# A change to a kernel

A Trainium2 kernel in raw Bass. Each change is traced through the code before it is run; then its result is given, and at the end why.

## The inputs

From the reference program:

~~~python
D_MODEL = 1024
BATCH = 1
SEQ = 512
DEPTH = 1
HEAD_DIM = 64
N_ATTN_HEADS = 8
ATTN_WIDTH = N_ATTN_HEADS * HEAD_DIM
N_RWKV_HEADS = 8
RWKV_WIDTH = N_RWKV_HEADS * HEAD_DIM
MIX_WIDTH = ATTN_WIDTH + RWKV_WIDTH
RWKV_DECAY_LORA = 32
RWKV_AAA_LORA = 32
RWKV_GATE_LORA = 96
RWKV_SHIFT_WIDTH = 3 * RWKV_WIDTH + RWKV_DECAY_LORA + RWKV_AAA_LORA + RWKV_GATE_LORA
IN_PROJ_WIDTH = 3 * ATTN_WIDTH + RWKV_SHIFT_WIDTH
RWKV_DECAY_SCALE = math.exp(-0.5)
RWKV_GN_EPS = HEAD_DIM * 1e-5
MOBA_BLOCK = 256
MOBA_TOPK = 3
MOBA_QCHUNK = 32
N_EXPERTS = 32
TOP_K = 4
D_EXPERT = D_MODEL
SWIGLU_LIMIT = 7.0
SWIGLU_ALPHA = 1.702
MOE_BLOCK = 256
NORM_EPS = 1e-6
NEG_INF = -1e30
kernel_name = "hymba_moba_rwkv7_gptoss_moe_block"
_drawn_inputs = setup_inputs
def setup_inputs(seed: int = 0) -> dict:
    key = jax.random.key(seed)
    ks = jax.random.split(key, 32)
    L, D, E, F = DEPTH, D_MODEL, N_EXPERTS, D_EXPERT
    nrm = lambda k, shape, s: jax.random.normal(k, shape, jnp.float32) * s
    return {
        "x": nrm(ks[0], (BATCH, SEQ, D), 1.0),
        "norm_mix_g": 1.0 + nrm(ks[1], (L, D), 0.05),
        "w_in": nrm(ks[2], (L, D, IN_PROJ_WIDTH), D ** -0.5),
        "attn_norm_g": 1.0 + nrm(ks[3], (L, ATTN_WIDTH), 0.05),
        "rwkv_mu": jax.random.uniform(ks[4], (L, RWKV_SHIFT_WIDTH), jnp.float32),
        "rwkv_w0": nrm(ks[5], (L, RWKV_WIDTH), 0.5),
        "rwkv_w2": nrm(ks[6], (L, RWKV_DECAY_LORA, RWKV_WIDTH), 0.1),
        "rwkv_a0": nrm(ks[7], (L, RWKV_WIDTH), 0.1),
        "rwkv_a2": nrm(ks[8], (L, RWKV_AAA_LORA, RWKV_WIDTH), 0.1),
        "rwkv_g2": nrm(ks[9], (L, RWKV_GATE_LORA, RWKV_WIDTH), RWKV_GATE_LORA ** -0.5),
        "rwkv_k_k": 0.85 + nrm(ks[10], (L, RWKV_WIDTH), 0.05),
        "rwkv_k_a": 1.0 + nrm(ks[11], (L, RWKV_WIDTH), 0.05),
        "rwkv_r_k": nrm(ks[12], (L, N_RWKV_HEADS, HEAD_DIM), 0.1),
        "rwkv_ln_g": 1.0 + nrm(ks[13], (L, RWKV_WIDTH), 0.05),
        "rwkv_ln_b": nrm(ks[14], (L, RWKV_WIDTH), 0.01),
        "w_out": nrm(ks[15], (L, MIX_WIDTH, D), MIX_WIDTH ** -0.5),
        "norm_ffn_g": 1.0 + nrm(ks[16], (L, D), 0.05),
        "w_router": nrm(ks[17], (L, D, E), D ** -0.5),
        "b_router": nrm(ks[18], (L, E), 0.01),
        "moe_w_gate": nrm(ks[19], (L, E, D, F), D ** -0.5),
        "moe_b_gate": nrm(ks[20], (L, E, F), 0.01),
        "moe_w_up": nrm(ks[21], (L, E, D, F), D ** -0.5),
        "moe_b_up": nrm(ks[22], (L, E, F), 0.01),
        "moe_w_down": nrm(ks[23], (L, E, F, D), F ** -0.5),
        "moe_b_down": nrm(ks[24], (L, E, D), 0.01),
        "norm_final_g": 1.0 + nrm(ks[25], (D,), 0.05),
    }
def setup_inputs(seed=0):
    import zlib
    import numpy as np
    out = dict(_drawn_inputs(seed))
    spreads = {}
    factors = {'rwkv_k_k': 15.085,
     'rwkv_ln_b': 5.495,
     'b_router': 2.725,
     'moe_b_gate': 8.0,
     'moe_b_up': 22.06,
     'moe_b_down': 8.0}
    for name, (base, spread) in spreads.items():
        noise = np.random.default_rng([zlib.crc32(name.encode()), seed]).standard_normal(out[name].shape)
        drawn = base * np.exp(spread * noise) if base else spread * noise
        out[name] = __import__('jax').numpy.asarray(drawn.astype(out[name].dtype))
    for name, factor in factors.items():
        out[name] = (out[name] * factor).astype(out[name].dtype)
    return out
~~~

## The kernel

This version passes the check below. Parts that the changes do not touch are left out, as marked.

~~~python
import math
from contextlib import ExitStack
import concourse.bass as bass
from concourse import mybir
def hymba_block(nc, t_in, out):
    F32, F32R, BF16 = mybir.dt.float32, mybir.dt.float32r, mybir.dt.bfloat16
    I32, U32 = mybir.dt.int32, mybir.dt.uint32
    ALU = mybir.AluOpType
    ACT = mybir.ActivationFunctionType
    AXX = mybir.AxisListType.X
    ds = bass.ds
    P = 128
    D, SEQ, HD = 1024, 512, 64
    TT = SEQ // P
    KT = D // P
    HP = 4
    CH = 64
# ... lines 18 to 30 left out
    NBT = NB + 2
    MU, W0, A0, KK_, KA_, RK_, LNG, LNB, ATG = 0, 14, 18, 22, 26, 30, 34, 38, 42
# ... lines 33 to 42 left out
    with ctx:
        pair = [ctx.enter_context(nc.psum_tensor(f"banks{2 * i}_{2 * i + 1}", [P, 1024], F32)) for i in range(4)]
        bank = [pair[i // 2][:, (i % 2) * 512:(i % 2) * 512 + 512] for i in range(8)]
        H = sb("residual", [P, TT, D])
# ... lines 47 to 71 left out
        par = sb("params", [P, 48], scope=pre)
# ... lines 73 to 75 left out
        w2a2 = sb("w2_a2", [64, 512], scope=pre)
# ... lines 77 to 82 left out
        n_k_k = sb("minus_k_k", [P, HP], scope=pre)
# ... lines 84 to 91 left out
        KX = sb("k_shifted", [P, HP, 512], scope=pre)
        VX = sb("v_shifted", [P, HP, 512], scope=pre)
        XL = sb("lora_shifted", [P, 2, 512], scope=pre)
# ... lines 95 to 97 left out
        QT = sb("qT", [P, HP, 512], scope=q_scope)
        KTT = sb("kT", [P, HP, 512], scope=q_scope)
# ... lines 100 to 109 left out
        SIG = sb("decay_sigmoid", [P, HP, 8, CH + 1], scope=a_scope)
        T4 = SIG[:, :, :, :].rearrange("p h c t -> p (h c t)")[:, 0:2048].rearrange("p (h t) -> p h t", h=HP)
        AV = sb("a_vec", [P, HP, 512], scope=a_scope)
        TL = sb("tanh_lora", [32, 512], scope=a_scope)
# ... lines 114 to 117 left out
        PR, SC, PRT = (H[:, k, :].rearrange("p (j k) -> p j k", j=2) for k in range(3))
# ... lines 119 to 122 left out
        KKN = sb("minus_kk", [P, HP, 512], scope=r_scope)
        BV = sb("b_vec", [P, HP, 512], scope=r_scope)
# ... lines 125 to 218 left out
        YG = [[raw2[:, 4 * tt + k, :] for k in range(TOPK)] for tt in range(3)] + \
# ... lines 220 to 224 left out
        def S(name):
            if name not in sems:
                sems[name] = ctx.enter_context(nc.semaphore(name))
            return sems[name]
        class Chain:
            def __init__(self, eng, name):
                self.eng, self.sem, self.base, self.n = eng, S(name), 0, 0
            def link(self, ins):
                self.n += 1
                ins.then_inc(self.sem, 1)
                self.eng.wait_ge(self.sem, self.base + self.n)
        hi_done, lo_done, w_used = S("hi_done"), S("lo_done"), S("weights_used")
        class Ring:
            def __init__(self, raw_, hi_, lo_, nraw, nhl, start, before, per=1):
                self.raw, self.hi, self.lo, self.nraw, self.nhl = raw_, hi_, lo_, nraw, nhl
                self.per = per
                self.landed = [S(f"weights_in_{i}") for i in range(nraw // per)]
                self.start = start
                self.before = before
            def load(self, sp, n, k, src, view=None):
                if not isinstance(n, int) or n >= self.start + self.nraw:
                    sp.wait_ge(lo_done, n - (self.nraw - self.per))
                at = k % self.nraw
                dst = self.raw[:, at:at + self.per, :].rearrange("p c n -> p (c n)")
                sp.dma_start(dst if view is None else view(dst), src).then_inc(self.landed[at // self.per], 16)
            def make_hi(self, act, n, k, turn, width=C):
                at = k % self.nraw // self.per
                act.wait_ge(self.landed[at], 16 * (turn + 1 + self.before[at]))
                if not isinstance(n, int) or n >= self.start + self.nhl:
                    act.wait_ge(w_used, n - (self.nhl - 1))
                act.activation(self.hi[:, k % self.nhl, 0:width], self.raw[:, k % self.nraw, 0:width], ACT.Copy)\
                    .then_inc(hi_done, 1)
            def make_lo(self, dve, n, k, width=C):
                dve.wait_ge(hi_done, n + 1)
                dve.tensor_tensor(self.lo[:, k % self.nhl, 0:width], self.raw[:, k % self.nraw, 0:width],
                                  self.hi[:, k % self.nhl, 0:width].bitcast(F32), ALU.subtract).then_inc(lo_done, 1)
        ring = Ring(raw, whi, wlo, NRAW, NHL, 0, [0] * NRAW)
        PAIR = 2
        xring = Ring(raw2, whi2, wlo2, NRAW2, NHL2, MOE0, [len(range(i, MOE0, NRAW)) for i in range(NRAW2 // PAIR)], PAIR)
# ... lines 264 to 270 stand in the diff
        UNITS = 4 * TT
        HALVES = 2 * (IN_CH - ATT0)
        def in_width(n):
            return 4 * 160 if CHUNKS[n][0] == LORA else C
        def ends_group(n):
            return n < IN_CH and CHUNKS[n][1] == (1 if CHUNKS[n][0] == LORA else 3)
        def mu_column(g, c):
            return 12 + c if g == LORA else 4 * (g - 3) + c
        def shifted(g, c):
            return XL[0:(64, 96)[c], c, :] if g == LORA else (RX, KX, VX)[g - 3][:, c, :]
        def in_bank(g, c):
            return bank[c][0:(64, 96)[c], :] if g == LORA else bank[c]
        def shifts_before(g):
            return EVICTED[g] - 4
        def parts_before(g):
            return {2: 0, LORA: 3, 4: 4, 5: 7, 3: 10}[g]
        UP0 = 16
        def base_of(i):
            return i * PER + (MOE0 + UP0 - PER)
        def slot_turn(i, k):
            return i * (PER // NRAW2) + ((UP0 + k) // NRAW2 - PER // NRAW2)
        def hi_range(act, a, b):
            for n in range(a, b):
                ring.make_hi(act, n, n, n // NRAW, in_width(n) if n < IN_CH else C)
        def lo_range(dve, a, b):
            for n in range(a, b):
                ring.make_lo(dve, n, n, in_width(n) if n < IN_CH else C)
        def three(pe, o, wh, wl, xh, xl, start, stop, w_moving, preset=False):
# ... lines 299 to 324 left out
        def _(sp):
# ... lines 326 to 346 left out
            for row, name in ((W0, "rwkv_w0"), (A0, "rwkv_a0"), (KK_, "rwkv_k_k"), (KA_, "rwkv_k_a"),
# ... lines 348 to 350 left out
            param(w2a2[0:32, :], t_in["rwkv_w2"][0])
            param(w2a2[32:64, :], t_in["rwkv_a2"][0])
# ... lines 353 to 431 left out
        def _(pool):
# ... lines 433 to 494 left out
            pool.memset(SIG[:, :, :, 0:1], 0.0).then_inc(S("sig_zero"), 1)
# ... lines 496 to 498 left out
            for h in range(HP):
                pool.wait_ge(S("key_factor"), h + 1)
                pool.wait_ge(S("kk_ok"), h + 1)
                ch.link(pool.tensor_tensor(KX[:, h, :], KX[:, h, :], T1[:, h, :], ALU.mult))
            RKP = par[:, RK_:RK_ + HP]
            def stage_keys(n):
# ... lines 505 to 507 left out
                pool.tensor_tensor(KSt[:, :, :].rearrange("p h (c t) -> p h c t", t=CH), tile_chunks(KX[:, :, :], n),
# ... lines 509 to 517 left out
            def stage_bonus(n):
                if n >= 1:
                    pool.wait_ge(S("bonus_ps"), n)
                ch.link(pool.tensor_tensor(BP[:, :, :], tiles(RX[:, :, :], n), tiles(KX[:, :, :], n), ALU.mult))
# ... lines 522 to 605 left out
        def split_hi(act, dst, ready, done):
            act.wait_ge(*ready)
            for b in range(2):
                ins = act.activation(dst[:, 4 * b:4 * b + 4, :].rearrange("p k t -> p (k t)"), bank[6 + b], ACT.Copy)
            ins.then_inc(done, 1)
# ... lines 611 to 629 left out
        def up_bias(act, i):
# ... lines 631 to 633 left out
            act.activation(pair[1][:, :], BU[:, :], ACT.Identity, bias=onesf[:, 0:1]).then_inc(S("up_bias"), 1)
# ... lines 635 to 651 left out
        def _(act):
            act.dma_start(g_mix[:, :], t_in["norm_mix_g"][0].rearrange("(p k) -> p k", k=KT)).then_inc(S("g_mix_in"), 16)
            for tt in range(TT):
                unused = (RX, KX)[tt // 2][:, 2 * (tt % 2):2 * (tt % 2) + 2, :].rearrange("p a t -> p (a t)")
# ... lines 656 to 669 left out
            for c in range(4):
                ins = act.activation(QT[:, c, :], bank[c], ACT.Copy, scale=HD ** -0.5)
            ins.then_inc(S("qv_out"), 1)
            hi_range(act, 8, SLOT0 + 3)
            def evict(n, c):
                g = CHUNKS[n][0]
                if c == (1 if g == LORA else 3):
                    act.wait_ge(w_used, n + 1)
                else:
                    act.wait_ge(S("group_ps"), parts_before(g) + c + 1)
                if g == 2:
                    act.activation(VA[:, c, :], bank[c], ACT.Copy).then_inc(S("qv_out"), 1)
                else:
                    i = mu_column(g, c)
                    rows = in_bank(g, c).shape[0]
                    act.activation(shifted(g, c), in_bank(g, c), ACT.Copy, scale=one_m_mu[0:rows, i:i + 1])\
                        .then_inc(S("unshifted_ok"), 1)
            def probs(u, j):
                nk = (u // 4 + 1) * P
                act.wait_ge(S("scores_ok"), u + 1)
                act.activation(PR[:, j, 0:nk], SC[:, j, 0:nk], ACT.Exp, bias=nmax[:, 2 * u + j:2 * u + j + 1],
                               accum_out=rsum[:, 2 * u + j:2 * u + j + 1]).then_inc(S("probs_ok"), 1)
            def probs_T(v, j):
                nk = (v // 4 + 1) * P
                act.wait_ge(S("probsT_ps"), 2 * v + j + 1)
                if v >= 1:
                    act.wait_ge(S("att_pv"), v)
                act.activation(PRT[:, j, 0:nk], bank[6][:, 0:nk], ACT.Copy).then_inc(S("probsT_ok"), 1)
            def kk_squares(a, b):
                act.wait_ge(S("shifted_ok"), 6)
                for h in range(a, b):
                    act.activation(T4[:, h, :], KX[:, h, :], ACT.Square, scale=n_k_k[:, h:h + 1]).then_inc(S("kk_sq"), 1)
            def norm_rows(n, b):
# ... lines 703 to 717 stand in the diff
                if n >= 1:
                    act.wait_ge(S("ab_tile"), n)
                    act.wait_ge(S("kr_tile"), 2 * n)
                cs = CS[:, :, 2 * n:2 * n + 2, :]
                act.activation(E01[:, :, :, :], cs, ACT.Exp, scale=-DECAY).then_inc(S("exp_ok"), 1)
                act.activation(EI[:, :, :, :], cs[:, :, :, 1:CH + 1], ACT.Exp, scale=DECAY).then_inc(S("exp_ok"), 1)
            def front_rows(n):
                for k, rows in enumerate((Bt, Kt, Vt)):
                    act.wait_ge(S("rows_ps"), 4 * n + k + 2)
                    act.activation(rows[n % 2][:, :, :], heads(FB[k + 1]), ACT.Copy).then_inc(S("bkv_rows"), 1)
            def front_AT(n):
                act.wait_ge(S("products_ps"), 3 * n + 2)
                act.activation(by_pair(AsT[:, n % 2]), two_banks(FB[2], 0), ACT.Copy).then_inc(S("AT_ok"), 1)
            def front_z0(n):
                act.wait_ge(S("z0_ps"), n + 1)
                act.activation(AZ[n % 2][:, :, 1, :], heads(FB[3]), ACT.Copy).then_inc(S("z0_rows"), 1)
            def back_uz(n):
                act.wait_ge(S("uz_ps"), n + 1)
                act.activation(UZ[:, :, 0:4, :].rearrange("p u h d -> p h u d"),
                               bank[IS[0]].rearrange("p (h u d) -> p h u d", h=4, u=2), ACT.Copy).then_inc(S("uz_rows"), 1)
            def back_out(n):
                act.wait_ge(S("out_ps"), n + 1)
                act.activation(RX[:, :, n * P:(n + 1) * P].rearrange("p h (c t) -> p c h t", c=2),
                               pair[FB[0] // 2][:, :].rearrange("p (c x h t) -> p x c h t", c=2, x=2, h=HP)[:, 0],
                               ACT.Copy).then_inc(S("rwkv_out"), 1)
            for n in range(SLOT0, ATT0):
                hi_range(act, n + 3, n + 4)
                if ends_group(n):
                    for c in range(3):
                        evict(n, c)
            for t in range(HALVES):
                n, h = ATT0 + t // 2, t % 2
                ends = ends_group(n)
                wide = CHUNKS[n][0] != LORA
                if 2 <= t <= UNITS + 1:
                    probs_T(t - 2, 1)
                if 1 <= t <= UNITS:
                    probs(t - 1, 1)
                if h == 0:
# ... lines 757 to 763 stand in the diff
                        act.wait_ge(S("shifted_ok"), 2)
                        act.activation(TL[:, :], XL[0:32, 0, :], ACT.Tanh).then_inc(S("lora_in"), 1)
# ... lines 766 to 794 stand in the diff
                    hi_range(act, n + 3, n + 4)
                    if t == 17:
                        norm_rows(0, 4)
# ... lines 798 to 804 stand in the diff
                    probs(t, 0)
            front_z0(0)
            evict(IN_CH - 1, 3)
            hi_range(act, IN_CH + NHL - 1, IN_CH + NHL)
            stage_act(1)
            for n in range(TT):
                if n >= 1:
                    back_out(n - 1)
                if n + 1 < TT:
                    front_rows(n + 1)
                    front_AT(n + 1)
                if n + 2 < TT:
                    stage_act(n + 2)
                back_uz(n)
                if n + 1 < TT:
                    front_z0(n + 1)
            for h in range(HP):
                act.wait_ge(S("gate_ps"), h + 1)
                act.activation(G[:, h, :], bank[h], ACT.Copy).then_inc(S("gate_out"), 1)
            back_out(TT - 1)
            def mix_high(c):
                if c < HP:
                    src = MA[:, c, :]
                else:
                    act.wait_ge(S("gn_normed"), c - HP + 1)
                    src = RX[:, c - HP, :]
                act.activation(mxh[:, c, :], src, ACT.Copy).then_inc(S("mix_hi_ok"), 1)
# ... lines 832 to 852 left out
            def gate_exp(tt):
                act.wait_ge(S("top_ok"), tt + 1)
                act.activation(gates[:, tt, :], top8[:, tt, 0:4], ACT.Exp, bias=ntop[:, tt:tt + 1],
# ... lines 856 to 907 left out
        def split_lo(dve, dst, high, ready, done):
            dve.wait_ge(*ready)
            for b in range(2):
                ins = dve.tensor_tensor(dst[:, 4 * b:4 * b + 4, :].rearrange("p k t -> p (k t)"), bank[6 + b],
                                        high[:, 4 * b:4 * b + 4, :].rearrange("p k t -> p (k t)").bitcast(F32),
                                        ALU.subtract)
            ins.then_inc(done, 1)
# ... lines 915 to 945 left out
        def _(dve):
# ... lines 947 to 970 left out
            ch.link(dve.tensor_copy(par[:, :], bank[7][:, 0:48]))
            dve.tensor_scalar(one_m_mu[:, :], par[:, MU:MU + 14], -1.0, 1.0, ALU.mult, ALU.add)
            dve.tensor_scalar(n_k_k[:, :], par[:, KK_:KK_ + 4], -1.0, None, ALU.mult)
            dve.tensor_scalar(one_m_ka[:, :], par[:, KA_:KA_ + 4], -1.0, 1.0, ALU.mult, ALU.add).then_inc(S("params_ok"), 1)
            lo_range(dve, 4, SLOT0 + 3)
            dve.wait_ge(w_used, SLOT0)
            for c in range(4):
                ins = dve.tensor_copy(KTT[:, c, :], bank[4 + c])
            ins.then_inc(S("group1_out"), 1)
            def shift(n, c):
# ... lines 981 to 983 left out
                dve.scalar_tensor_tensor(x[:, 1:512], o[:, 0:511], par[0:o.shape[0], MU + i:MU + i + 1], x[:, 1:512],
                                         ALU.mult, ALU.add).then_inc(S("shifted_ok"), 1)
            def biased_scores(u):
                nk = (u // 4 + 1) * P
                dve.wait_ge(S("scores_ps"), u + 1)
                for j in range(2):
                    if u >= 1:
                        dve.wait_ge(S("probs_ok"), 2 * u - 1 + j)
                    ins = dve.scalar_tensor_tensor(SC[:, j, 0:nk], dist[:, 512 - nk:512], 2.0 ** -(2 * (u % 4) + j + 1),
                                                   bank[4 + j][:, 0:nk], ALU.mult, ALU.add)
                ch.link(ins)
                dve.reduce_max(nmax[:, 2 * u:2 * u + 2], SC[:, :, 0:nk], AXX, negate=True).then_inc(S("scores_ok"), 1)
            def queries_out(qt):
                dve.wait_ge(S("att_pv"), 4 * (qt + 1))
                if qt >= 2:
                    dve.wait_ge(S("attT_ps"), qt - 1)
                ch.link(dve.reciprocal(rinv[:, 8 * qt:8 * qt + 8], rsum[:, 8 * qt:8 * qt + 8]))
                dve.tensor_tensor(ONS[qt % 2], bank[7].rearrange("p (h d) -> p h d", d=HD),
                                  bc(rinv[:, 8 * qt:8 * qt + 8], [P, 8, HD], 2), ALU.mult).then_inc(S("att_ms"), 1)
            def queries_ms(qt):
                dve.wait_ge(S("att_ms"), 2 * qt + 1)
                ch.link(dve.tensor_tensor(OSQ, ONS[qt % 2], ONS[qt % 2], ALU.mult))
                ch.link(dve.reduce_sum(hss[:, qt, :], OSQ, AXX))
                dve.tensor_scalar(hss[:, qt, :], hss[:, qt, :], 1.0 / HD, EPS, ALU.mult, ALU.add).then_inc(S("att_ms"), 1)
            def queries_scaled(qt):
                dve.wait_ge(S("att_rms"), qt + 1)
                dve.tensor_tensor(ONS[qt % 2], ONS[qt % 2], bc(hrs[:, qt, :], [P, 8, HD], 2), ALU.mult)\
                    .then_inc(S("att_on"), 1)
            def gain(qt, b):
                dve.wait_ge(S("attT_ps"), qt + 1)
                dve.tensor_tensor(MA[:, :, qt * P:(qt + 1) * P], bank[b].rearrange("p (c t) -> p c t", t=P),
                                  bc(par[:, ATG:ATG + 4], [P, 4, P], 2), ALU.mult).then_inc(S("att_gained"), 1)
            dve.wait_ge(S("consts_ok"), 3)
            def inverse_root(y, x, tmp):
                ch.link(dve.reciprocal(y, y))
                ch.link(dve.tensor_tensor(tmp, y, y, ALU.mult))
                ch.link(dve.scalar_tensor_tensor(tmp, tmp, -0.5, x, ALU.mult, ALU.mult))
                ch.link(dve.scalar_tensor_tensor(y, tmp, 1.5, y, ALU.add, ALU.mult))
            def scan(h):
                dve.wait_ge(S("sig_ok"), h + 1)
                return dve.tensor_tensor_scan(CS[:, h, :, :].rearrange("p c t -> p (c t)"), SCM[:, :],
# ... lines 1025 to 1035 stand in the diff
            def m42(m):
                return m.unsqueeze(1).unsqueeze(1).to_broadcast([P, HP, 2, CH])
            def stage_ab(n):
                dve.wait_ge(S("exp_ok"), 2 * n + 2)
                if n >= 2:
                    dve.wait_ge(S("state_written"), 2 * n - 1)
                dve.tensor_copy(DEC[:, n % 2], E01[:, :, :, CH:CH + 1])
                dve.tensor_tensor(ASt[:, :, :].rearrange("p h (c t) -> p h c t", t=CH), tile_chunks(KKN[:, :, :], n),
                                  E01[:, :, :, 0:CH], ALU.mult)
                dve.tensor_tensor(BSt[:, :, :].rearrange("p h (c t) -> p h c t", t=CH), tile_chunks(BV[:, :, :], n),
                                  EI[:, :, :, :], ALU.mult).then_inc(S("ab_tile"), 1)
            def front_a(n):
                dve.wait_ge(S("rows_ps"), 4 * n + 1)
                dve.tensor_copy(AZ[n % 2][:, :, 0, :], heads(FB[0])).then_inc(S("a_rows"), 1)
            def front_X(n):
                dve.wait_ge(S("products_ps"), 3 * n + 1)
                dve.tensor_tensor(by_pair(Xi[:, n % 2]), two_banks(FB[0], 0), m42(lvl[:, 0, :]), ALU.mult)                    .then_inc(S("X_masked"), 1)
                dve.wait_ge(S("AT_ok"), n + 1)
                dve.tensor_tensor(XiT[:, n % 2], AsT[:, n % 2], m8(lvl0T[:, :]), ALU.mult).then_inc(S("X_masked"), 1)
            def front_X_eye(n):
                dve.wait_ge(S("X_masked"), 2 * n + 2)
                for x in (Xi, XiT):
                    dve.tensor_tensor(x[:, n % 2], x[:, n % 2], eye8, ALU.add).then_inc(S("X_ok"), 1)
            def front_TK(n):
                dve.wait_ge(S("products_ps"), 3 * n + 1)
                dve.tensor_tensor(by_pair(TKm[:, :, :]), two_banks(FB[0], 1), m42(mask_su[:, :]), ALU.mult)                    .then_inc(S("TK_ok"), 1)
            def front_RB(n):
                dve.wait_ge(S("products_ps"), 3 * n + 3)
# ... lines 1064 to 1081 left out
                    if l < 5:
                        xi = of_level(Xi[:, n % 2, hs, :], l, 0)
                        dve.tensor_tensor(xi, xi, of_level(heads(IV[g])[:, 0:4, :], l, 0), ALU.add)
                    xt = of_level(XiT[:, n % 2, hs, :], l, 1)
                    dve.tensor_tensor(xt, xt, of_level(heads(IV[g])[:, 4:8, :], l, 1), ALU.add).then_inc(S("inv_ok"), 1)
            def back_uz_rows(n):
                dve.wait_ge(S("uz_ps"), n + 1)
                dve.tensor_copy(UZ[:, :, 4:8, :].rearrange("p u h d -> p h u d"),
                                bank[IS[1]].rearrange("p (h u d) -> p h u d", h=4, u=2)).then_inc(S("uz_rows_b"), 1)
            def back_maps(n):
                both = pair[IV[0] // 2][:, :].rearrange("p (c x h t) -> p x c h t", c=2, x=2, h=HP)
                dve.wait_ge(S("maps_ps"), n + 1)
                dve.tensor_tensor(MTm[:, :, :, :], both[:, 0],
                                  eye_c[:, :].unsqueeze(1).unsqueeze(1).to_broadcast([P, 2, HP, CH]), ALU.add)                    .then_inc(S("map_ok"), 1)
                dve.tensor_tensor(R2[:, :, :].rearrange("p h (c t) -> p c h t", c=2), both[:, 1],
                                  RSt[:, n % 2].rearrange("p h (c t) -> p c h t", c=2), ALU.add).then_inc(S("r2_ok"), 1)
            def state(n, c):
                dve.wait_ge(S("chain_ps"), 2 * n + c + 1)
                dve.tensor_tensor(ST[:, (c + 1) % 2], heads(FB[2 + c])[:, 0:4, :],
                                  DEC[:, n % 2, :, c, :].to_broadcast([P, HP, CH]), ALU.mult)\
                    .then_inc(S("state_written"), 1)
            for n in range(SLOT0, ATT0):
                lo_range(dve, n + 3, n + 4)
            for t in range(HALVES):
                n, h = ATT0 + t // 2, t % 2
                ends = ends_group(n)
                wide = CHUNKS[n][0] != LORA
                if t in (10, 14, 18):
# ... lines 1110 to 1120 stand in the diff
                        queries_scaled((t - 8) // 4)
                    if t == 16:
# ... lines 1123 to 1164 stand in the diff
                level_masks(n, 1)
                if n >= 1:
                    state(n - 1, 0)
                level_adds(n, 1)
                if n >= 1:
                    state(n - 1, 1)
                    if more:
                        stage_ab(n + 1)
                level_masks(n, 2)
                if n == 0:
                    front_RB(0)
                    front_RK(0)
                level_adds(n, 2)
                if n == 0:
                    front_bonus(0)
                    stage_ab(1)
                elif more:
                    front_a(n + 1)
                level_masks(n, 3)
                level_adds(n, 3)
                if n == 0:
                    front_a(1)
                elif more:
                    front_X(n + 1)
                level_masks(n, 4)
                if more and n >= 1:
                    front_X_eye(n + 1)
                level_adds(n, 4)
                if n == 0:
                    front_X(1)
                elif more:
                    front_TK(n + 1)
                level_masks(n, 5)
                if n == 0:
                    front_X_eye(1)
                elif more:
                    front_RB(n + 1)
                level_adds(n, 5)
                if n == 0:
                    front_TK(1)
# ... lines 1205 to 1227 left out
            def gated_bonus(h):
                dve.wait_ge(S("gate_out"), h + 1)
                dve.scalar_tensor_tensor(VX[:, h, :], VX[:, h, :], par[:, LNB + h:LNB + h + 1], G[:, h, :],
# ... lines 1231 to 1243 left out
            for h in range(HP):
                dve.wait_ge(S("norm_bc"), HP + h + 1)
                dve.wait_ge(S("gn_scaled"), h + 1)
                ch.link(dve.scalar_tensor_tensor(RX[:, h, :], RX[:, h, :], par[:, LNG + h:LNG + h + 1], bank[4 + h],
# ... lines 1248 to 1315 left out
            for b in range(4):
                ins = dve.tensor_scalar(nbv[:, b, :], cnt, float(P * b) if b else -1.0, None, ALU.is_gt)
            ch.link(ins)
# ... lines 1319 to 1327 left out
            NP = TT * TOPK
# ... lines 1329 to 1335 left out
            for v in range(3):
                ins = dve.tensor_tensor(rhsv[:, v], dcmp[:, :, :], bc(pair_ids[:, v, :], [P, NP, NBT], 2), ALU.mult)
            ins.then_inc(S("pairs_ok"), 1)
# ... lines 1339 to 1378 left out
            for tt in range(TT):
                dve.wait_ge(S("down_bias_ps"), tt + 1)
                ins = dve.tensor_tensor(H[:, tt, :], H[:, tt, :], pair[(0, 1, 3, 2)[tt]][:, :], ALU.add)
            ch.link(ins)
            dve.wait_ge(S("y_stored"), nb * 16)
            for tt in range(TT + 1):
                if tt < TT:
                    for k in range(TOPK):
                        if k % 2 == 0:
                            dve.wait_ge(S(f"y_pairs_in{tt}{k // 2}"), 16 if tt < 3 else 32)
                        ins = dve.scalar_tensor_tensor(H[:, tt, :], YG[tt][k], gates[:, tt, k:k + 1], H[:, tt, :],
                                                       ALU.mult, ALU.add)
                        if k < TOPK - 1:
                            ch.link(ins)
                    ins.then_inc(S("combined"), 1)
# ... lines 1394 to 1402 left out
        def _(pe):
# ... lines 1404 to 1432 left out
            def bank_free(g, c):
                if g == 2:
                    pe.wait_ge(S("qv_out"), 1)
                elif g == LORA or (g == 4 and c >= 2):
                    pe.wait_ge(S("qv_out"), c + 2)
                elif g == 4:
# ... lines 1439 to 1441 left out
            def in_part(n, part):
# ... lines 1443 to 1463 left out
                elif ends_group(n) and (g != LORA or part == 1):
# ... lines 1465 to 1478 left out
            def values(w):
                qt = w // 4
                pe.wait_ge(S("probsT_ok"), 2 * w + 2)
                if w == 0:
                    pe.wait_ge(S("qv_out"), 5)
                elif w % 4 == 0:
# ... lines 1485 to 1491 left out
                                         VA[:, c, h * HD:(h + 1) * HD], start=c == 0, stop=c == qt)
                last.then_inc(S("att_pv"), 1)
            def probs_flip(v, j):
                pe.wait_ge(S("probs_ok"), 2 * v + j + 1)
                if v or j:
                    pe.wait_ge(S("probsT_ok"), 2 * v + j)
                for c in range(v // 4 + 1):
                    last = flip(bank[6][:, c * P:(c + 1) * P], PR[:, j, c * P:(c + 1) * P])
                last.then_inc(S("probsT_ps"), 1)
            def att_flip(qt, b):
                pe.wait_ge(S("att_on"), qt + 1)
                if qt < 3:
                    pe.wait_ge(S("att_ms"), 2 * qt + 3)
                else:
                    pe.wait_ge(S("att_gained"), 3)
                on = ONS[qt % 2].rearrange("p h d -> p (h d)")
                for c in range(4):
                    last = flip(bank[b][:, c * P:(c + 1) * P], on[:, c * P:(c + 1) * P])
                last.then_inc(S("attT_ps"), 1)
            def norm_sums(sq, b, at=0):
                for h in range(HP):
                    for tt in range(TT):
                        last = pe.matmul(bank[b][:, at + 8 * tt + 2 * h:at + 8 * tt + 2 * h + 2], sq[:, h, tt * P:(tt + 1) * P],
                                         head_ones[:, 0:P:HD], start=True, stop=True)
                last.then_inc(S("norm_ps"), 1)
            def norm_flip(n, b):
                pe.wait_ge(S("norm_inv"), n + 1)
# ... lines 1519 to 1546 stand in the diff
            def cols(k, n=CH):
                return slice(n * k, n * k + n)
            def rows_of(n, which=range(4)):
                if 0 in which:
                    pe.wait_ge(S("ab_tile"), n + 1)
                    if n == 1:
                        pe.wait_ge(S("RK_ok"), 1)
                    if n >= 1:
                        pe.wait_ge(S("bonus_ok"), n)
                        pe.wait_ge(S("z0_rows"), n)
                    if n >= 2:
                        pe.wait_ge(S("rwkv_out"), n)
                        pe.wait_ge(S("state_written"), 2 * n - 1)
                for b, t in enumerate((ASt[:, :, :], BSt[:, :, :], KSt[:, :, :], tiles(VX[:, :, :], n))):
                    if b not in which:
                        continue
                    if n == 0:
                        if b < 2:
                            pe.wait_ge(S("sig_ok"), 2 * HP)
                            pe.wait_ge(S("kk_ok"), HP)
                        elif b == 2:
                            pe.wait_ge(S("probsT_ok"), 2 * UNITS)
                        else:
                            pe.wait_ge(S("att_gained"), TT)
                            pe.wait_ge(S("shifted_ok"), 10)
                    if b == 2:
                        pe.wait_ge(S("kr_tile"), 2 * n + 1)
                    for h in range(HP):
# ... lines 1575 to 1687 left out
                pe.wait_ge(S("map_ok"), n + 1)
                pe.wait_ge(S("r2_ok"), n + 1)
                pe.wait_ge(S("state_written"), 2 * n + c + 1)
                for h in range(HP):
                    for j in range(2):
                        last = pe.matmul(bank[FB[2 + c]][half(j), cols(h)], MTm[half(j), c, h, :], ST[half(j), c, h, :],
                                         start=False, stop=True, skip_group_check=True)
                last.then_inc(S("chain_ps"), 1)
                for h in range(HP):
                    for j in range(2):
                        last = pe.matmul(bank[FB[c]][half(j), cols(h)], ST[half(j), c, h, :],
                                         R2[half(j), h, half(c)], start=False, stop=True, skip_group_check=True)
                if c == 1:
                    last.then_inc(S("out_ps"), 1)
            for n in range(SLOT0, ATT0):
                pe.wait_ge(lo_done, n + 1)
                for part in range(4):
                    in_part(n, part)
            for t in range(HALVES):
                n, h = ATT0 + t // 2, t % 2
                if h == 0:
                    pe.wait_ge(lo_done, n + 1)
                if t in (10, 14, 18):
                    att_flip((t - 10) // 4, 7)
                if t < UNITS:
                    scores(t)
                if t == 16:
                    pe.wait_ge(S("scores_ok"), UNITS)
# ... lines 1716 to 1740 stand in the diff
                in_part(n, 2 * h)
                if 1 <= t <= UNITS:
                    probs_flip(t - 1, 0)
                if 2 <= t <= UNITS + 1:
                    values(t - 2)
# ... lines 1746 to 1758 stand in the diff
            for n in range(TT):
                more = n + 1 < TT
                level_step(n, 1)
                if n >= 1:
                    chain(n - 1, 0)
                level_inv(n, 1)
                if n >= 1:
                    chain(n - 1, 1)
                level_step(n, 2)
                if n == 0:
                    front_K(0)
                level_inv(n, 2)
                if n == 0:
                    front_bonus(0)
                elif more:
                    rows_of(n + 1)
                level_step(n, 3)
                level_inv(n, 3)
                if n == 0:
                    rows_of(1)
                elif more:
                    front_A(n + 1)
                    front_AT(n + 1)
                level_step(n, 4)
                level_inv(n, 4)
                if n == 0:
                    front_A(1)
                    front_AT(1)
# ... lines 1787 to 1797 left out
            def gate(h):
                pe.matmul(bank[h], g2[:, h * P:(h + 1) * P], XL[0:96, 1, :], start=True, stop=True)\
# ... lines 1800 to 1832 left out
            for h in range(HP):
                norm_spread(1, h, 4 + h)
# ... lines 1835 to 1841 left out
            def out_tile(tt):
                for f in range(2):
                    for c in range(HP, OUT_CH):
# ... lines 1845 to 1850 left out
                        elif c == OUT_CH - 1:
# ... lines 1852 to 1885 left out
            NP = TT * TOPK
# ... lines 1887 to 1991 left out
~~~

## The check

Each version is built for the chip and then run in the instruction-level simulator with its race detector on. The run must end, and the outputs must be finite and agree with the reference within bounds. A version can fail by a data race, a semaphore race, a deadlock, NaN or inf, wrong values, a read of memory that it has not written, or a refusal by the build. The simulator fills memory that was never written with NaN and refuses most reads of bytes that still belong to an earlier tile.

## Change 1, to the kernel above

~~~diff
--- before.py
+++ after.py
@@ -264,7 +264,8 @@
         LORA = 6
         IN_GROUPS = (0, 1, 2, LORA, 4, 5, 3)
         CHUNKS = [(g, q) for g in IN_GROUPS for q in range(2 if g == LORA else 4)]
-        A_BANKS = (5, 5, 4, 5)
+        D_BANKS = (5, 5, 4, 5)
+        K_BANKS = (4, 6, 4, 6)
         EVICTED = {2: 0, LORA: 4, 4: 6, 5: 10, 3: 14}
         SLOT0 = 8
         ATT0 = 12
@@ -703,15 +704,15 @@
                 act.wait_ge(S("normT_ps"), n + 1)
                 act.activation((NRT0, NRT1)[n][:, :], bank[b][0:8, :], ACT.Copy).then_inc(S("normT_ok"), 1)
             def decay_sigmoid(h):
-                act.wait_ge(S("lora_ps"), h + 1)
-                act.activation(SIG[:, h, :, 1:CH + 1], bank[5].rearrange("p (c t) -> p c t", t=CH), ACT.Sigmoid,
+                act.wait_ge(S("lora_ps"), HP + h + 1)
+                act.activation(SIG[:, h, :, 1:CH + 1], bank[D_BANKS[h]].rearrange("p (c t) -> p c t", t=CH), ACT.Sigmoid,
                                bias=par[:, W0 + h:W0 + h + 1]).then_inc(S("sig_ok"), 1)
             def a_sigmoid(h):
-                act.wait_ge(S("lora_ps"), HP + h + 1)
-                act.activation(AV[:, h, :], bank[A_BANKS[h]], ACT.Sigmoid, bias=par[:, A0 + h:A0 + h + 1])\
+                act.wait_ge(S("lora_ps"), h + 1)
+                act.activation(AV[:, h, :], bank[5], ACT.Sigmoid, bias=par[:, A0 + h:A0 + h + 1])\
                     .then_inc(S("sig_ok"), 1)
             def key_factor(h):
-                act.wait_ge(S("sig_ok"), HP + h + 1)
+                act.wait_ge(S("sig_ok"), h + 1)
                 act.activation(T1[:, h, :], AV[:, h, :], ACT.Identity, scale=par[:, KA_ + h:KA_ + h + 1],
                                bias=one_m_ka[:, h:h + 1]).then_inc(S("key_factor"), 1)
             def stage_act(n):
@@ -757,7 +758,8 @@
                     if ends_group(n - 1):
                         evict(n - 1, 3 if CHUNKS[n - 1][0] != LORA else 1)
                     if t == 18:
-                        decay_sigmoid(1)
+                        a_sigmoid(1)
+                        key_factor(0)
                     if ends and wide:
                         evict(n, 0)
                     if t == 8:
@@ -766,29 +768,26 @@
                     if t == 14:
                         kk_squares(2, HP)
                     if t == 18:
-                        decay_sigmoid(2)
+                        a_sigmoid(2)
+                        key_factor(1)
                     if t == 20:
-                        key_factor(0)
-                        a_sigmoid(1)
-                        a_sigmoid(2)
-                        a_sigmoid(3)
                         for k in range(1, HP):
-                            key_factor(k)
+                            decay_sigmoid(k)
                         act.activation(XL[0:96, 1, :], XL[0:96, 1, :], ACT.Sigmoid).then_inc(S("rwkv_out"), 1)
-                    if t == 22:
+                    if t == 24:
                         front_rows(0)
-                    if t == 24:
+                    if t == 26:
                         front_AT(0)
                 else:
                     if t == 17:
-                        act.wait_ge(S("sig_zero"), 1)
-                        decay_sigmoid(0)
+                        a_sigmoid(0)
                     if ends:
                         evict(n, 1 if wide else 0)
                     if t == 13:
                         kk_squares(0, 2)
                     if t == 19:
-                        decay_sigmoid(3)
+                        a_sigmoid(3)
+                        key_factor(2)
                     if t == 21:
                         act.wait_ge(S("scans_ok"), 1)
                         stage_act(0)
@@ -798,7 +797,9 @@
                     if ends and wide:
                         evict(n, 2)
                     if t == 19:
-                        a_sigmoid(0)
+                        act.wait_ge(S("sig_zero"), 1)
+                        decay_sigmoid(0)
+                        key_factor(3)
                 if 1 <= t <= UNITS:
                     probs_T(t - 1, 0)
                 if t < UNITS:
@@ -1025,11 +1026,11 @@
                                               SIG[:, h, :, :].rearrange("p c t -> p (c t)"), 0.0, ALU.mult, ALU.add)
             def minus_kk(h):
                 dve.wait_ge(S("norm_bc"), h + 1)
-                dve.scalar_tensor_tensor(KKN[:, h, :], KX[:, h, :], n_k_k[:, h:h + 1], bank[4], ALU.mult, ALU.mult)\
+                dve.scalar_tensor_tensor(KKN[:, h, :], KX[:, h, :], n_k_k[:, h:h + 1], bank[K_BANKS[h]], ALU.mult, ALU.mult)\
                     .then_inc(S("kk_ok"), 1)
             def b_vec(h):
                 dve.wait_ge(S("kk_ok"), h + 1)
-                dve.wait_ge(S("sig_ok"), HP + h + 1)
+                dve.wait_ge(S("sig_ok"), h + 1)
                 return dve.scalar_tensor_tensor(BV[:, h, :], KKN[:, h, :], -1.0, AV[:, h, :], ALU.mult, ALU.mult)
             def m8(m, n=8):
                 return bc(m, [P, n, CH], 1)
@@ -1110,11 +1111,15 @@
                     gain((t - 10) // 4, 7)
                 if t < UNITS:
                     biased_scores(t)
+                if t == 18:
+                    minus_kk(0)
                 if h == 0:
                     if ends_group(n - 1) and CHUNKS[n - 1][0] != 2:
                         shift(n - 1, 3 if CHUNKS[n - 1][0] != LORA else 1)
                     if ends and wide:
                         shift(n, 0)
+                    if t == 18:
+                        minus_kk(1)
                     if t in (6, 10, 14, 18):
                         queries_ms((t - 6) // 4)
                     if t in (8, 12, 16):
@@ -1123,42 +1128,37 @@
                         dve.wait_ge(S("norm_ps"), 1)
                         dve.tensor_scalar(NV[:, :], bank[4][:, 384:384 + 8 * TT], 1e-24, None, ALU.max)\
                             .then_inc(S("norm_in"), 1)
-                    if t == 18:
-                        scan(1)
-                        minus_kk(0)
                     if t == 20:
-                        b_vec(0)
-                        minus_kk(3)
-                        b_vec(1)
+                        b_vec(2)
+                        ch.link(b_vec(3))
+                        for k in range(HP):
+                            ins = scan(k)
+                        ins.then_inc(S("scans_ok"), 1)
                     if t == 22:
                         stage_ab(0)
+                    if t == 24:
                         front_a(0)
-                    if t == 24:
+                    if t == 26:
                         front_X(0)
+                        front_TK(0)
+                        front_X_eye(0)
                 else:
                     if ends:
                         shift(n, 1 if wide else 0)
                     if t == 19:
-                        scan(2)
-                        minus_kk(1)
+                        minus_kk(2)
+                        b_vec(0)
                     if t == 21:
-                        b_vec(2)
-                        ch.link(b_vec(3))
                         gain(3, 7)
                     lo_range(dve, n + 3, n + 4)
                     if ends and wide:
                         shift(n, 2)
                     if t in (5, 9, 13, 17):
                         queries_out((t - 5) // 4)
-                    if t == 17:
-                        scan(0)
                     if t == 19:
-                        minus_kk(2)
-                        scan(3).then_inc(S("scans_ok"), 1)
+                        minus_kk(3)
+                        b_vec(1)
                         queries_scaled(3)
-                    if t == 25:
-                        front_X_eye(0)
-                        front_TK(0)
             shift(IN_CH - 1, 3)
             for n in range(TT):
                 more = n + 1 < TT
@@ -1519,28 +1519,30 @@
                 for tt in range(TT):
                     last = flip(bank[b][0:8, tt * P:(tt + 1) * P], NR[:, 8 * tt:8 * tt + 8])
                 last.then_inc(S("normT_ps"), 1)
-            def norm_spread(n, h, b=4):
+            def norm_spread(n, h, b):
                 if n == 0:
                     if h == 0:
                         pe.wait_ge(S("normT_ok"), 1)
+                    elif h == 1:
+                        pe.wait_ge(S("probsT_ok"), 2 * UNITS)
                     else:
-                        pe.wait_ge(S("kk_ok"), h)
+                        pe.wait_ge(S("kk_ok"), h - 1)
                 pe.matmul(bank[b], sel_T[:, h * P:(h + 1) * P], (NRT0, NRT1)[n][:, :], start=True, stop=True)\
                     .then_inc(S("norm_bc"), 1)
             def lora_decay(h):
+                if D_BANKS[h] == 4:
+                    pe.wait_ge(S("kk_ok"), 3)
+                else:
+                    pe.wait_ge(S("sig_ok"), HP + (0, 1, 0, 2)[h])
+                pe.matmul(bank[D_BANKS[h]], w2a2[0:32, h * P:(h + 1) * P], TL[:, :], start=True, stop=True)\
+                    .then_inc(S("lora_ps"), 1)
+            def lora_a(h):
                 if h == 0:
                     pe.wait_ge(S("lora_in"), 1)
                     pe.wait_ge(S("scores_ok"), UNITS)
                 else:
                     pe.wait_ge(S("sig_ok"), h)
-                pe.matmul(bank[5], w2a2[0:32, h * P:(h + 1) * P], TL[:, :], start=True, stop=True)\
-                    .then_inc(S("lora_ps"), 1)
-            def lora_a(h):
-                if A_BANKS[h] == 4:
-                    pe.wait_ge(S("kk_ok"), HP)
-                else:
-                    pe.wait_ge(S("sig_ok"), HP + (0, 1, 0, 2)[h])
-                pe.matmul(bank[A_BANKS[h]], w2a2[32:64, h * P:(h + 1) * P], XL[32:64, 0, :], start=True, stop=True)\
+                pe.matmul(bank[5], w2a2[32:64, h * P:(h + 1) * P], XL[32:64, 0, :], start=True, stop=True)\
                     .then_inc(S("lora_ps"), 1)
             def half(j):
                 return slice(64 * j, 64 * j + 64)
@@ -1716,25 +1718,25 @@
                     pe.wait_ge(S("kk_sq"), HP)
                     norm_sums(T4, 4, 384)
                 if t == 17:
-                    lora_decay(0)
+                    lora_a(0)
                 if t == 18:
+                    lora_a(1)
+                    norm_spread(0, 0, 4)
+                if t == 19:
+                    lora_a(3)
+                    norm_spread(0, 2, 4)
+                if t == 20:
                     lora_decay(1)
-                    norm_spread(0, 0)
-                if t == 19:
-                    lora_decay(3)
-                    norm_spread(0, 2)
-                if t == 20:
-                    lora_a(1)
-                    lora_a(2)
+                    lora_decay(2)
                 if t == 21:
                     att_flip(3, 7)
-                if t == 22:
+                if t == 23:
                     rows_of(0, (0, 1))
-                if t == 23:
+                if t == 24:
                     rows_of(0, (2, 3))
-                if t == 24:
+                if t == 25:
                     front_A(0)
-                if t == 25:
+                if t == 26:
                     front_AT(0)
                 if t == 27:
                     front_Z(0)
@@ -1746,13 +1748,13 @@
                 if t == 17:
                     norm_flip(0, 4)
                 if t == 18:
-                    lora_decay(2)
-                    norm_spread(0, 1)
+                    lora_a(2)
+                    norm_spread(0, 1, 6)
                 if t == 19:
-                    lora_a(0)
-                    norm_spread(0, 3)
+                    lora_decay(0)
+                    norm_spread(0, 3, 6)
                 if t == 20:
-                    lora_a(3)
+                    lora_decay(3)
                 in_part(n, 2 * h + 1)
                 if 1 <= t <= UNITS:
                     probs_flip(t - 1, 1)
~~~

### Trace

1. Hunks in diff order.
 - Constants: `A_BANKS` becomes `D_BANKS = (5, 5, 4, 5)`; `K_BANKS = (4, 6, 4, 6)` is added.
 - ACT helpers: `decay_sigmoid(h)` waits `lora_ps` HP+h+1 and reads `bank[D_BANKS[h]]`; `a_sigmoid(h)` waits `lora_ps` h+1 and reads bank 5; `key_factor(h)` waits `sig_ok` h+1.
 - ACT loop, t = 17 to 26: the a sigmoids come first and the decay sigmoids after; `front_rows(0)` and `front_AT(0)` move two halves later.
 - DVE helpers: `minus_kk` reads `K_BANKS[h]`; `b_vec` waits `sig_ok` h+1.
 - DVE loop: `minus_kk`, `b_vec`, the four scans, `stage_ab(0)` and the front steps move.
 - PE helpers: `norm_spread` takes a bank; `lora_decay` and `lora_a` swap waits and banks.
 - PE loop: the lora, spread, rows and front calls move.

2. `lora_ps` order. PE issues `lora_a(0)` at t=17; a1 and then a2 at t=18; a3 and then d0 at t=19; d1, d2 and d3 at t=20. Matmuls complete in program order by the Trainium skill's TensorE page, so the counts are a0..a3 = 1..4 and d0..d3 = 5..8. `a_sigmoid(h)` at h+1 and `decay_sigmoid(h)` at 4+h+1 match.

3. Does bank 5 get overwritten before it is read? `lora_a(0)` waits `scores_ok` UNITS, and `lora_a(h)` waits `sig_ok` h, the previous a sigmoid. ACT issues a0 (t=17), a1, a2 (t=18), a3, d0 (t=19), d1, d2, d3 (t=20), so `sig_ok` 1..4 are the a's and 5..8 the decays. `lora_decay(0)` waits 4+0 = 4, a3 read. `lora_decay(1)` waits 5, d0 read. `lora_decay(3)` waits 4+2 = 6, d1 read. Bank 5 is closed by these counts.

4. Banks 4 and 6. `norm_spread(0,0,4)` waits `normT_ok`, so ACT has copied the flip out of bank 4. `norm_spread(0,1,6)` waits `probsT_ok` 32; the last such increment is `probs_T(15,1)` at ACT t=17, so bank 6's reader is finished. Spread 2 into bank 4 waits `kk_ok` 1, `minus_kk(0)` done; spread 3 into bank 6 waits `kk_ok` 2, `minus_kk(1)` done. `lora_decay(2)` into bank 4 waits `kk_ok` 3, `minus_kk(2)` done. DVE issues kk 0, 1, 2, 3 in that order, so the counts name the right heads. Both banks close.

5. Could PE and DVE stop each other at t=18 to 19? DVE `minus_kk(0)` needs spread 0, which PE issues after `lora_a(1)` (needs `sig_ok` 1, from ACT t=17). Spread 1 follows `lora_a(2)`, needing `sig_ok` 2 from ACT t=18. PE at t=19 needs `sig_ok` 3 and `kk_ok` 1, then `sig_ok` 4 from ACT t=19, which needs `lora_ps` 4, already issued. ACT d0 needs `lora_ps` 5, issued right after. No cycle is found among the printed waits.

6. `key_factor(k)` and `b_vec(k)` read `AV[:, k]`, written by `a_sigmoid(k)`. With the new order that is `sig_ok` k+1, and both waits were changed to it. `key_factor(0)` follows a1, so its own wait names a0. `b_vec(0)` at DVE t=19 waits `kk_ok` 1 and `sig_ok` 1. These close.

7. Who else waits on `sig_ok`? `rows_of(0, ...)` waits 2*HP = 8, all eight, which is order-independent and covers bank 5 and bank 4 for its reuse. The remaining reader is `scan`:
 `def scan(h): dve.wait_ge(S("sig_ok"), h + 1)`
 followed by `tensor_tensor_scan(CS[:, h...], SCM, SIG[:, h, :, :]...)`. The diff's DVE hunk starts at the `SIG[...]` line of this statement as context, so the wait above it is unaltered. Formerly `sig_ok` h+1 meant `decay_sigmoid(h)`. Now it means `a_sigmoid(h)`. Does another wait restore the order?

8. By hand at DVE t=20 (n=22, h=0). Before the scans:
 - `shift(21, 3)`, since chunk 21 ends group 5. Its waiting lines are left out; at most it follows ACT's `evict(21, 3)`, which sits at the head of ACT's t=20 work. That comes after d0 (t=19) but before `for k in range(1, HP): decay_sigmoid(k)`.
 - `b_vec(2)`: `kk_ok` 3, `sig_ok` 3.
 - `ch.link(b_vec(3))`: `kk_ok` 4, `sig_ok` 4, then the DVE's own chain count.
 - `scan(0..3)`: `sig_ok` 1, 2, 3, 4, all already met.
 `kk_ok` 4 comes from the DVE itself and `sig_ok` 4 is a3. No printed wait reaches 6, 7 or 8, the increments of d1, d2 and d3.

9. What do the unordered accesses touch? ACT writes `SIG[:, 1, :, 1:65]`, then heads 2 and 3, each after a PE matmul at t=20; DVE reads the same bytes in `scan(1)` to `scan(3)`. The Trainium skill's architecture page says that engines run in parallel and synchronise only through semaphores. Position within t=20 on two queues is therefore no order. The scan could read what `T4`, an alias of the first 2048 of 2080 elements per partition, left there. Could the ACT side be forced earlier by PE? `lora_decay(1)` waits only `sig_ok` 5, and nothing holds DVE back for it. Head 0 is at best covered by the left-out wait in `shift`; heads 1 to 3 are not covered in any case.

10. Does the later chain hide it? `scans_ok` is raised after scan 3, and ACT's `stage_act(0)` at t=21 waits on it, which orders CS after the scans but not the scans after the sigmoids. The old code raised it with scan 3 under a wait that then named d3.

11. The rest briefly. `front_rows(0)`, `front_AT(0)` and the DVE front steps move later beside their PE producers at t=23 to 26. `decay_sigmoid(0)` still has the `sig_zero` wait before it, so the zero column precedes ACT's first decay sigmoid write in SIG. Memory growth is none.

12. Weighing: the bank moves and swapped counts hold, but `scan` keeps a wait that now names another sigmoid. The unordered read and write of SIG heads 1 to 3 exists on every schedule, whichever side arrives first. Stale values or an unwritten tail of SIG are consequences of the same missing order. The forecast is a data race on SIG between ACT's decay sigmoids and DVE's scans.

Verdict before the run: it fails with a data race (chance of passing: 3 in 100).

### Result

The version failed with a data race.

~~~text
RaceCondition: Single-core race (core 0)
READ(decay_sigmoid) without proper synchronization with prior op WRITE(decay_sigmoid) which is Activation instruction #136, but this READ is only synchronized with Activation instructions through #135.
Prior Instruction I-1344 : ACT Activation wait:S[lora_ps]>=6 out=[dt.float32@decay_sigmoid_set+521:[[2080, 128], [65, 8], [1, 64]]] in=[dt.float32@banks4_5_set+512:[[1024, 128], [1, 512]], dt.float32@params_set+15:[[48, 128], [1, 1]], 1, 0] func=ActivationFunctionType.Sigmoid  update:S[sig_ok]++1
Current Instruction I-2415 : DVE TensorScalarPtr wait:S[sig_ok]>=2 out=[dt.float32@decay_cumsum_set+520:[[2080, 128], [1, 520]]] in=[dt.float32@scan_mult_set:[[520, 128], [1, 520]], 0, dt.float32@decay_sigmoid_set+520:[[2080, 128], [1, 520]]] op0=AluOpType.mult reverse0=False op1=AluOpType.add reverse1=False apply_transpose=False is_tensor_scalar_addr=False is_scalar_tensor_tensor=True is_tensor_tensor_scan=True negate_second_output=False 
~~~

## Trying a fix

Steps 7 to 9 found it: I-2415 is `scan(1)`, satisfied at `sig_ok` 2, while I-1344 is `decay_sigmoid(1)`, whose increment is the sixth. The wait must be HP + h + 1; the printed users of `sig_ok` hold no other such slip.

~~~diff
--- before.py
+++ after.py
@@ -1022,5 +1022,5 @@
                 ch.link(dve.scalar_tensor_tensor(y, tmp, 1.5, y, ALU.add, ALU.mult))
             def scan(h):
-                dve.wait_ge(S("sig_ok"), h + 1)
+                dve.wait_ge(S("sig_ok"), HP + h + 1)
                 return dve.tensor_tensor_scan(CS[:, h, :, :].rearrange("p c t -> p (c t)"), SCM[:, :],
                                               SIG[:, h, :, :].rearrange("p c t -> p (c t)"), 0.0, ALU.mult, ALU.add)
~~~

The scans then wait for counts 5 to 8, the four decay sigmoids in head order. The longer wait could close a cycle, but the three matmuls at t=20 wait only for `sig_ok` 5 and 6 and `kk_ok` 3, all raised without the scans, and `shift(21, 3)` precedes them. What remains is a hidden second fault: `key_factor` and `b_vec` write earlier, and the left-out placement of T1 and BV could clash with older readers. Chance of passing: 84 in 100.

The patched version passed the check.

The run confirms the count: with `HP + h + 1` each scan waits for its own head's decay sigmoid, and no cycle closes. The patched version was not run on a chip. This cures the fault with no more order than each read needs and gives up no part of the change. The clash over T1 and BV, a guess at left-out lines, did not appear.

## Why change 1 failed

A count names a producer only as long as the order of the increments holds. In the passing kernel ACT ran `decay_sigmoid(0..3)` first, so `sig_ok` 1 to 4 marked the heads of `SIG` and protected `scan(h)` at `h + 1`. `key_factor` and `b_vec` were renumbered for the new order; `scan` was not. A chip would be exposed too: by the Trainium skill's architecture page engines synchronise only through semaphores, so the scan could take old bytes.

The trace in hindsight. The forecast was right. Steps 7 to 9 decided it. Step 1 is wrong in two details that do not bear on the verdict: the diff leaves `stage_ab(0)` under `if t == 22`, and the `norm_spread` calls keep their halves and only gain a bank argument. Step 8 rested in part on the left-out waits in `shift`, and step 9 left head 0 open for that reason. The message fits that account: the read is ordered up to the ACT instruction just before the head 1 write, likely `evict(21, 3)`, reached through `shift(21, 3)`. The patched version differs from the failing one by the `scan` wait alone, so the bank counts of steps 3 and 4 and the progress argument of step 5 met no objection in the simulator.

To carry over. When a change reorders the increments of a shared semaphore, list every wait on that semaphore, unedited ones included, and recount which producer each number now names.
